# Reordering of the first-half key and query transposes in the latent-attention section, across TensorE, ScalarE and VectorE

A Trainium2 kernel in raw Bass, reviewed for correctness before it was run.

## The reference

~~~python
import jax, jax.numpy as jnp
from jax import lax
import numpy as np
import math
D_MODEL = 1024
BATCH = 1
SEQ = 256
DEPTH = 2
N_MIXERS = 2
N_CONV_LAYERS = (DEPTH + 1) // 2
N_MLA_LAYERS = DEPTH // 2
N_DENSE_LAYERS = (DEPTH + 1) // 2
N_MOE_LAYERS = DEPTH // 2
CONV_WIDTH = 3
N_HEADS = 8
QK_NOPE_DIM = 128
QK_ROPE_DIM = 64
QK_HEAD_DIM = QK_NOPE_DIM + QK_ROPE_DIM
V_HEAD_DIM = 128
Q_LORA_RANK = 384
KV_LORA_RANK = 256
ROPE_THETA = 10000.0
Q_BLOCK = 128
D_FF_DENSE = 2816
N_EXPERTS = 8
TOP_K = 2
D_FF_EXPERT = 2048
EPS = 1e-6
def rmsnorm(x, g):
    xf = x.astype(jnp.float32)
    y = xf * lax.rsqrt(jnp.mean(xf * xf, axis=-1, keepdims=True) + EPS)
    return (y * g.astype(jnp.float32)).astype(x.dtype)
def rope_tables(positions):
    inv_freq = ROPE_THETA ** (-jnp.arange(0, QK_ROPE_DIM, 2, dtype=jnp.float32) / QK_ROPE_DIM)
    ang = positions.astype(jnp.float32)[..., None] * inv_freq
    return jnp.cos(ang)[:, :, None, :], jnp.sin(ang)[:, :, None, :]
def apply_rope(x, cos, sin):
    x1, x2 = jnp.split(x, 2, axis=-1)
    cos = cos.astype(x.dtype)
    sin = sin.astype(x.dtype)
    return jnp.concatenate([x1 * cos - x2 * sin, x2 * cos + x1 * sin], axis=-1)
def short_conv_mixer(h, w_in, w_conv, w_out):
    seq = h.shape[1]
    b_gate, c_gate, u = jnp.split(h @ w_in, 3, axis=-1)
    v = c_gate * u
    vp = jnp.pad(v, ((0, 0), (CONV_WIDTH - 1, 0), (0, 0)))
    conv = vp[:, 0:seq] * w_conv[0]
    for k in range(1, CONV_WIDTH):
        conv = conv + vp[:, k:k + seq] * w_conv[k]
    return (b_gate * conv) @ w_out
def mla_mixer(h, cos, sin, w_down, q_a_norm, kv_a_norm, w_uq, w_ukv, q_norm, k_norm, w_o):
    bsz, seq, _ = h.shape
    down = h @ w_down
    c_q = rmsnorm(down[..., :Q_LORA_RANK], q_a_norm)
    c_kv = rmsnorm(down[..., Q_LORA_RANK:Q_LORA_RANK + KV_LORA_RANK], kv_a_norm)
    k_rope = down[..., Q_LORA_RANK + KV_LORA_RANK:]
    q = (c_q @ w_uq).reshape(bsz, seq, N_HEADS, QK_HEAD_DIM)
    kv = (c_kv @ w_ukv).reshape(bsz, seq, N_HEADS, QK_NOPE_DIM + V_HEAD_DIM)
    k_nope, v = kv[..., :QK_NOPE_DIM], kv[..., QK_NOPE_DIM:]
    k_rope_h = jnp.broadcast_to(k_rope[:, :, None, :], (bsz, seq, N_HEADS, QK_ROPE_DIM))
    k = jnp.concatenate([k_nope, k_rope_h], axis=-1)
    q = rmsnorm(q, q_norm)
    k = rmsnorm(k, k_norm)
    q = jnp.concatenate([q[..., :QK_NOPE_DIM], apply_rope(q[..., QK_NOPE_DIM:], cos, sin)], axis=-1)
    k = jnp.concatenate([k[..., :QK_NOPE_DIM], apply_rope(k[..., QK_NOPE_DIM:], cos, sin)], axis=-1)
    scale = QK_HEAD_DIM ** -0.5
    neg = jnp.finfo(jnp.float32).min
    outs = []
    for blk in range(seq // Q_BLOCK):
        s0 = blk * Q_BLOCK
        end = s0 + Q_BLOCK
        scores = jnp.einsum('bqhd,bkhd->bhqk', q[:, s0:end], k[:, :end]).astype(jnp.float32) * scale
        mask = jnp.arange(end)[None, :] <= (s0 + jnp.arange(Q_BLOCK))[:, None]
        p = jax.nn.softmax(jnp.where(mask, scores, neg), axis=-1).astype(v.dtype)
        outs.append(jnp.einsum('bhqk,bkhd->bqhd', p, v[:, :end]))
    o = jnp.concatenate(outs, axis=1).reshape(bsz, seq, N_HEADS * V_HEAD_DIM)
    return o @ w_o
def swiglu(h, w_gate, w_up, w_down):
    return (jax.nn.silu(h @ w_gate) * (h @ w_up)) @ w_down
def moe_swiglu(h, router, w_gate, w_up, w_down):
    bsz, seq, d = h.shape
    ht = h.reshape(bsz * seq, d)
    probs = jax.nn.softmax((ht @ router).astype(jnp.float32), axis=-1)
    vals, idx = lax.top_k(probs, TOP_K)
    wts = vals / jnp.sum(vals, axis=-1, keepdims=True)
    gates = jnp.einsum('tk,tke->te', wts, jax.nn.one_hot(idx, N_EXPERTS, dtype=jnp.float32)).astype(h.dtype)
    out = jnp.zeros_like(ht)
    for e in range(N_EXPERTS):
        out = out + gates[:, e:e + 1] * swiglu(ht, w_gate[e], w_up[e], w_down[e])
    return out.reshape(bsz, seq, d)
def first_inputs(seed: int = 0) -> dict:
    key = jax.random.key(seed)
    ks = jax.random.split(key, 24)
    f32 = jnp.float32
    res_scale = (2 * DEPTH) ** -0.5
    def w(k, shape, fan_in, extra=1.0):
        return jax.random.normal(k, shape, f32) * (fan_in ** -0.5) * extra
    def gain(k, shape):
        return 1.0 + 0.02 * jax.random.normal(k, shape, f32)
    x = jax.random.normal(ks[0], (BATCH, SEQ, D_MODEL), f32)
    start = jax.random.randint(ks[1], (BATCH, 1), 0, 4096, dtype=jnp.int32)
    positions = (start + jnp.arange(SEQ, dtype=jnp.int32)[None, :]).astype(jnp.int32)
    return {
        "x": x,
        "positions": positions,
        "norm_mix": gain(ks[2], (DEPTH, D_MODEL)),
        "norm_ffn": gain(ks[3], (DEPTH, D_MODEL)),
        "conv_w_in": w(ks[4], (N_CONV_LAYERS, D_MODEL, 3 * D_MODEL), D_MODEL),
        "conv_w": w(ks[5], (N_CONV_LAYERS, CONV_WIDTH, D_MODEL), CONV_WIDTH),
        "conv_w_out": w(ks[6], (N_CONV_LAYERS, D_MODEL, D_MODEL), D_MODEL, res_scale),
        "mla_w_down": w(ks[7], (N_MLA_LAYERS, D_MODEL, Q_LORA_RANK + KV_LORA_RANK + QK_ROPE_DIM), D_MODEL),
        "mla_q_a_norm": gain(ks[8], (N_MLA_LAYERS, Q_LORA_RANK)),
        "mla_kv_a_norm": gain(ks[9], (N_MLA_LAYERS, KV_LORA_RANK)),
        "mla_w_uq": w(ks[10], (N_MLA_LAYERS, Q_LORA_RANK, N_HEADS * QK_HEAD_DIM), Q_LORA_RANK),
        "mla_w_ukv": w(ks[11], (N_MLA_LAYERS, KV_LORA_RANK, N_HEADS * (QK_NOPE_DIM + V_HEAD_DIM)), KV_LORA_RANK),
        "mla_q_norm": gain(ks[12], (N_MLA_LAYERS, QK_HEAD_DIM)),
        "mla_k_norm": gain(ks[13], (N_MLA_LAYERS, QK_HEAD_DIM)),
        "mla_w_o": w(ks[14], (N_MLA_LAYERS, N_HEADS * V_HEAD_DIM, D_MODEL), N_HEADS * V_HEAD_DIM, res_scale),
        "ffn_w_gate": w(ks[15], (N_DENSE_LAYERS, D_MODEL, D_FF_DENSE), D_MODEL),
        "ffn_w_up": w(ks[16], (N_DENSE_LAYERS, D_MODEL, D_FF_DENSE), D_MODEL),
        "ffn_w_down": w(ks[17], (N_DENSE_LAYERS, D_FF_DENSE, D_MODEL), D_FF_DENSE, res_scale),
        "moe_router": w(ks[18], (N_MOE_LAYERS, D_MODEL, N_EXPERTS), D_MODEL),
        "moe_w_gate": w(ks[19], (N_MOE_LAYERS, N_EXPERTS, D_MODEL, D_FF_EXPERT), D_MODEL),
        "moe_w_up": w(ks[20], (N_MOE_LAYERS, N_EXPERTS, D_MODEL, D_FF_EXPERT), D_MODEL),
        "moe_w_down": w(ks[21], (N_MOE_LAYERS, N_EXPERTS, D_FF_EXPERT, D_MODEL), D_FF_EXPERT, res_scale),
    }
def first_block(x, positions, norm_mix, norm_ffn, conv_w_in, conv_w, conv_w_out,
              mla_w_down, mla_q_a_norm, mla_kv_a_norm, mla_w_uq, mla_w_ukv,
              mla_q_norm, mla_k_norm, mla_w_o, ffn_w_gate, ffn_w_up, ffn_w_down,
              moe_router, moe_w_gate, moe_w_up, moe_w_down):
    cos, sin = rope_tables(positions)
    for i in range(DEPTH):
        j = i // 2
        h = rmsnorm(x, norm_mix[i])
        if i % N_MIXERS == 0:
            x = x + short_conv_mixer(h, conv_w_in[j], conv_w[j], conv_w_out[j])
        else:
            x = x + mla_mixer(h, cos, sin, mla_w_down[j], mla_q_a_norm[j], mla_kv_a_norm[j],
                              mla_w_uq[j], mla_w_ukv[j], mla_q_norm[j], mla_k_norm[j], mla_w_o[j])
        h = rmsnorm(x, norm_ffn[i])
        if i % 2 == 0:
            x = x + swiglu(h, ffn_w_gate[j], ffn_w_up[j], ffn_w_down[j])
        else:
            x = x + moe_swiglu(h, moe_router[j], moe_w_gate[j], moe_w_up[j], moe_w_down[j])
    return x
DEPTH_2 = 1
HEAD_DIM = 64
A_Q_HEADS = 8
A_KV_HEADS = 2
A_GROUP = A_Q_HEADS // A_KV_HEADS
B_HEADS = 4
B_V_DIM = 2 * HEAD_DIM
A_Q = A_Q_HEADS * HEAD_DIM
A_KV = A_KV_HEADS * HEAD_DIM
B_QK = B_HEADS * 2 * HEAD_DIM
B_V = B_HEADS * B_V_DIM
MIX_WIDTH = A_Q + B_V
IN_WIDTH = A_Q + 2 * A_KV + 2 * B_QK + B_V
D_FF = 4 * D_MODEL
GRID_W = 64
REL_BUCKETS = 32
REL_MAX_DIST = 128
def rmsnorm_2(x, g):
    xf = x.astype(jnp.float32)
    y = xf * lax.rsqrt(jnp.mean(xf * xf, axis=-1, keepdims=True) + EPS)
    return (y * g.astype(jnp.float32)).astype(x.dtype)
def axial_rope_tables(seq_len, dtype):
    rows = seq_len // GRID_W
    row = jnp.broadcast_to(jnp.arange(rows)[:, None], (rows, GRID_W)).reshape(-1).astype(jnp.float32)
    col = jnp.broadcast_to(jnp.arange(GRID_W)[None, :], (rows, GRID_W)).reshape(-1).astype(jnp.float32)
    half = HEAD_DIM // 2
    inv_freq = 1.0 / (ROPE_THETA ** (jnp.arange(0, half, 2, dtype=jnp.float32) / half))
    ang_r = row[:, None] * inv_freq[None, :]
    ang_c = col[:, None] * inv_freq[None, :]
    return tuple(t.astype(dtype) for t in (jnp.cos(ang_r), jnp.sin(ang_r), jnp.cos(ang_c), jnp.sin(ang_c)))
def rope_rotate(x, cos, sin):
    x1, x2 = jnp.split(x, 2, axis=-1)
    c = cos[None, :, None, :]
    s = sin[None, :, None, :]
    return jnp.concatenate([x1 * c - x2 * s, x2 * c + x1 * s], axis=-1)
def apply_axial_rope(x, tables):
    cr, sr, cc, sc = tables
    xr, xc = jnp.split(x, 2, axis=-1)
    return jnp.concatenate([rope_rotate(xr, cr, sr), rope_rotate(xc, cc, sc)], axis=-1)
def t5_bucket(rel):
    nb = REL_BUCKETS // 2
    max_exact = nb // 2
    ret = (rel > 0).astype(jnp.int32) * nb
    n = jnp.abs(rel)
    nf = jnp.maximum(n, 1).astype(jnp.float32)
    large = max_exact + (jnp.log(nf / max_exact) / math.log(REL_MAX_DIST / max_exact) * (nb - max_exact)).astype(jnp.int32)
    large = jnp.minimum(large, nb - 1)
    return ret + jnp.where(n < max_exact, n, large)
def gqa_axial_attention(q, k, v):
    B, S = q.shape[0], q.shape[1]
    nblk = S // Q_BLOCK
    scale = HEAD_DIM ** -0.5
    qb = q.reshape(B, nblk, Q_BLOCK, A_KV_HEADS, A_GROUP, HEAD_DIM).transpose(1, 0, 3, 4, 2, 5)
    kt = k.transpose(0, 2, 1, 3)
    vt = v.transpose(0, 2, 1, 3)
    def block(qblk):
        s = jnp.einsum('bkgqd,bksd->bkgqs', qblk, kt).astype(jnp.float32) * scale
        p = jax.nn.softmax(s, axis=-1)
        return jnp.einsum('bkgqs,bksd->bkgqd', p.astype(vt.dtype), vt)
    o = lax.map(block, qb)
    return o.transpose(1, 0, 4, 2, 3, 5).reshape(B, S, A_Q)
def differential_attention(q, k, v, lam, rel_bias):
    B, S = q.shape[0], q.shape[1]
    nblk = S // Q_BLOCK
    scale = HEAD_DIM ** -0.5
    qb = q.reshape(B, nblk, Q_BLOCK, B_HEADS, 2, HEAD_DIM).transpose(1, 0, 3, 4, 2, 5)
    kt = k.transpose(0, 2, 3, 1, 4)
    vt = v.transpose(0, 2, 1, 3)
    starts = jnp.arange(nblk, dtype=jnp.int32) * Q_BLOCK
    k_pos = jnp.arange(S, dtype=jnp.int32)
    lam32 = lam.astype(jnp.float32)
    def block(args):
        qblk, start = args
        q_pos = start + jnp.arange(Q_BLOCK, dtype=jnp.int32)
        bucket = t5_bucket(k_pos[None, :] - q_pos[:, None])
        bias = rel_bias[bucket].astype(jnp.float32).transpose(2, 0, 1)
        s = jnp.einsum('bhcqd,bhcsd->bhcqs', qblk, kt).astype(jnp.float32) * scale + bias[None, :, None]
        p = jax.nn.softmax(s, axis=-1)
        attn = p[:, :, 0] - lam32 * p[:, :, 1]
        return jnp.einsum('bhqs,bhse->bhqe', attn.astype(vt.dtype), vt)
    o = lax.map(block, (qb, starts))
    return o.transpose(1, 0, 3, 2, 4).reshape(B, S, B_HEADS, B_V_DIM)
def second_inputs(seed: int = 0) -> dict:
    key = jax.random.key(seed)
    ks = jax.random.split(key, 20)
    f32 = jnp.float32
    nrm = lambda k, shape, s: jax.random.normal(k, shape, f32) * s
    return {
        "x": nrm(ks[0], (BATCH, SEQ, D_MODEL), 1.0),
        "attn_norm_g": 1.0 + nrm(ks[1], (DEPTH_2, D_MODEL), 0.05),
        "w_in": nrm(ks[2], (DEPTH_2, D_MODEL, IN_WIDTH), D_MODEL ** -0.5),
        "a_q_norm_g": 1.0 + nrm(ks[3], (DEPTH_2, HEAD_DIM), 0.05),
        "a_k_norm_g": 1.0 + nrm(ks[4], (DEPTH_2, HEAD_DIM), 0.05),
        "b_q_norm_g": 1.0 + nrm(ks[5], (DEPTH_2, HEAD_DIM), 0.05),
        "b_k_norm_g": 1.0 + nrm(ks[6], (DEPTH_2, HEAD_DIM), 0.05),
        "lambda_q1": nrm(ks[7], (DEPTH_2, HEAD_DIM), 0.1),
        "lambda_k1": nrm(ks[8], (DEPTH_2, HEAD_DIM), 0.1),
        "lambda_q2": nrm(ks[9], (DEPTH_2, HEAD_DIM), 0.1),
        "lambda_k2": nrm(ks[10], (DEPTH_2, HEAD_DIM), 0.1),
        "b_subln_g": 1.0 + nrm(ks[11], (DEPTH_2, B_V_DIM), 0.05),
        "rel_bias": nrm(ks[12], (REL_BUCKETS, B_HEADS), 0.5),
        "w_out": nrm(ks[13], (DEPTH_2, MIX_WIDTH, D_MODEL), MIX_WIDTH ** -0.5),
        "mlp_norm_g": 1.0 + nrm(ks[14], (DEPTH_2, D_MODEL), 0.05),
        "w_up": nrm(ks[15], (DEPTH_2, D_MODEL, D_FF), D_MODEL ** -0.5),
        "w_down": nrm(ks[16], (DEPTH_2, D_FF, D_MODEL), D_FF ** -0.5),
    }
def second_block(x, attn_norm_g, w_in, a_q_norm_g, a_k_norm_g, b_q_norm_g, b_k_norm_g,
              lambda_q1, lambda_k1, lambda_q2, lambda_k2, b_subln_g, rel_bias,
              w_out, mlp_norm_g, w_up, w_down):
    B, S, _ = x.shape
    rope_tables = axial_rope_tables(S, x.dtype)
    split_pts = np.cumsum([A_Q, A_KV, A_KV, B_QK, B_QK])[:].tolist()
    for l in range(DEPTH_2):
        h = rmsnorm_2(x, attn_norm_g[l])
        proj = jnp.einsum('bsd,de->bse', h, w_in[l])
        qa, ka, va, qb, kb, vb = jnp.split(proj, split_pts, axis=-1)
        qa = rmsnorm_2(qa.reshape(B, S, A_Q_HEADS, HEAD_DIM), a_q_norm_g[l])
        ka = rmsnorm_2(ka.reshape(B, S, A_KV_HEADS, HEAD_DIM), a_k_norm_g[l])
        qa = apply_axial_rope(qa, rope_tables).reshape(B, S, A_KV_HEADS, A_GROUP, HEAD_DIM)
        ka = apply_axial_rope(ka, rope_tables)
        va = va.reshape(B, S, A_KV_HEADS, HEAD_DIM)
        out_a = gqa_axial_attention(qa, ka, va)
        lambda_init = 0.8 - 0.6 * math.exp(-0.3 * l)
        lam = (jnp.exp(jnp.sum(lambda_q1[l].astype(jnp.float32) * lambda_k1[l].astype(jnp.float32)))
               - jnp.exp(jnp.sum(lambda_q2[l].astype(jnp.float32) * lambda_k2[l].astype(jnp.float32)))
               + lambda_init)
        qb = rmsnorm_2(qb.reshape(B, S, B_HEADS, 2, HEAD_DIM), b_q_norm_g[l])
        kb = rmsnorm_2(kb.reshape(B, S, B_HEADS, 2, HEAD_DIM), b_k_norm_g[l])
        vb = vb.reshape(B, S, B_HEADS, B_V_DIM)
        ob = differential_attention(qb, kb, vb, lam, rel_bias)
        out_b = (rmsnorm_2(ob, b_subln_g[l]) * (1.0 - lambda_init)).reshape(B, S, B_V)
        mixed = jnp.concatenate([out_a, out_b], axis=-1)
        x = x + jnp.einsum('bse,ed->bsd', mixed, w_out[l])
        h = rmsnorm_2(x, mlp_norm_g[l])
        u = jnp.einsum('bsd,df->bsf', h, w_up[l])
        u = jnp.square(jax.nn.relu(u))
        x = x + jnp.einsum('bsf,fd->bsd', u, w_down[l])
    return x
def setup_inputs(seed=0):
    out = dict(first_inputs(seed))
    for name, value in second_inputs(seed + 1).items():
        if name != "x":
            out[name + "_2"] = value
    return out
def reference(
    x, positions, norm_mix, norm_ffn, conv_w_in, conv_w, conv_w_out, mla_w_down, mla_q_a_norm,
    mla_kv_a_norm, mla_w_uq, mla_w_ukv, mla_q_norm, mla_k_norm, mla_w_o, ffn_w_gate, ffn_w_up,
    ffn_w_down, moe_router, moe_w_gate, moe_w_up, moe_w_down, attn_norm_g_2, w_in_2,
    a_q_norm_g_2, a_k_norm_g_2, b_q_norm_g_2, b_k_norm_g_2, lambda_q1_2, lambda_k1_2,
    lambda_q2_2, lambda_k2_2, b_subln_g_2, rel_bias_2, w_out_2, mlp_norm_g_2, w_up_2, w_down_2,
):
    x = first_block(
        x, positions, norm_mix, norm_ffn, conv_w_in, conv_w, conv_w_out, mla_w_down,
        mla_q_a_norm, mla_kv_a_norm, mla_w_uq, mla_w_ukv, mla_q_norm, mla_k_norm, mla_w_o,
        ffn_w_gate, ffn_w_up, ffn_w_down, moe_router, moe_w_gate, moe_w_up, moe_w_down,
    )
    return second_block(
        x, attn_norm_g_2, w_in_2, a_q_norm_g_2, a_k_norm_g_2, b_q_norm_g_2, b_k_norm_g_2,
        lambda_q1_2, lambda_k1_2, lambda_q2_2, lambda_k2_2, b_subln_g_2, rel_bias_2, w_out_2,
        mlp_norm_g_2, w_up_2, w_down_2,
    )
_drawn_inputs = setup_inputs
def setup_inputs(seed=0):
    import zlib
    import numpy as np
    out = dict(_drawn_inputs(seed))
    spreads = {}
    factors = {'mla_q_a_norm': 8.0,
     'mla_kv_a_norm': 5.695,
     'mla_q_norm': 8.0,
     'mla_k_norm': 7.214,
     'a_q_norm_g_2': 8.0,
     'a_k_norm_g_2': 8.0,
     'b_k_norm_g_2': 10.461,
     'lambda_q1_2': 8.717,
     'lambda_k2_2': 24.414,
     'b_q_norm_g_2': 2.696,
     'b_subln_g_2': 5.709,
     'mlp_norm_g_2': 2.717}
    for name, (base, spread) in spreads.items():
        noise = np.random.default_rng([zlib.crc32(name.encode()), seed]).standard_normal(out[name].shape)
        drawn = base * np.exp(spread * noise) if base else spread * noise
        out[name] = __import__('jax').numpy.asarray(drawn.astype(out[name].dtype))
    for name, factor in factors.items():
        out[name] = (out[name] * factor).astype(out[name].dtype)
    return out
~~~

## The kernel before

This version passed the check below.

Parts that the change does not touch are left out, as marked.

~~~python
from contextlib import ExitStack
import numpy as np
import concourse.bass as bass
from concourse import mybir
F32 = mybir.dt.float32
F32R = mybir.dt.float32r
I32 = mybir.dt.int32
U32 = mybir.dt.uint32
ALU = mybir.AluOpType
ACT = mybir.ActivationFunctionType
AX = mybir.AxisListType
P = 128
D = 1024
TOK = 256
NT = TOK // P
KD = D // P
EPS = 1e-6
UNIT = 1024
WIDE = 512
RAW = 6
SPLIT = 6
ROUND = 2 * RAW
NH = 8
NOPE, ROPE, VD = 128, 64, 128
QH = NOPE + ROPE
QR, KVR = 384, 256
HD = 64
AQ, AKV, BQK, BV = 512, 128, 512, 512
IN2 = AQ + 2 * AKV + 2 * BQK + BV
NB2 = 4
BUCKETS = 32
LAMBDA0 = 0.8 - 0.6 * 1.0
FF1, FFE, FF2, NE = 2816, 2048, 4096, 8
FG = 256
CAP = P
FM = 512
NF2 = FF2 // FM
MORE = 2 * TOK // (CAP + 1)
U_IN = 0
U_OUT = U_IN + 24
U_FF1 = U_OUT + 8
U_DOWN = U_FF1 + 6 * (FF1 // FG)
U_UQ = U_DOWN + 6
U_WO = U_UQ + 10
U_MOE = U_WO + 8
# ... lines 46 to 48 left out
U_END = U_FF2 + 8 * (FF2 // FM)
TOTAL = U_END + 2
R0, KA, QA0, VA, KB, QB0, VB = (U_UQ + n for n in (0, 2, 3, 5, 6, 7, 9))
HALVED = (R0 + 1, QA0 + 1, QB0 + 1)
WO_UNITS = ((0, 0), (0, 1), (1, 0), (1, 1), (2, 0), (3, 0), (2, 1), (3, 1))
DONE_FF1 = NT * (FF1 // FG)
DONE_MOE = DONE_FF1 + NE * (FFE // FG)
CONV_CHUNKS = (2, 4, 0, 3, 5, 1)
IN2_CHUNKS = (1, 0, 2, 3)
COLS = {}
_at = 0
for _name, _n in (("mix0", 8), ("ffn0", 8), ("mix1", 8), ("ffn1", 8), ("attn2", 8), ("mlp2", 8), ("qa", 3), ("kva", 2),
                  ("qn", 1), ("kn", 1), ("conv", 24), ("bq", 1), ("bk", 1), ("sub", 1), ("router", 64)):
    COLS[_name] = _at
    _at += _n
NCOLS = _at
ROWS = {}
# ... lines 66 to 69 left out
NROWS = _at
FIXED = {}
# ... lines 72 to 76 left out
NFIXED = _at
TWO_PI = 2.0 * np.pi
PI_A = 6.28125
PI_B = float(np.float32(np.round((TWO_PI - PI_A) * 2.0 ** 21) / 2.0 ** 21))
PI_C = float(TWO_PI - PI_A - PI_B)
ROUNDER = 1.5 * 2.0 ** 23
PI_IN = 3.1415925
def build(nc, x_in, pos_in, weights, cols_in, rows_in, fixed_in, onehot_in, relb_in, out):
    ctx = ExitStack()
    with ctx:
        def sb(name, shape, dt=F32):
            return ctx.enter_context(nc.sbuf_tensor(name, shape, dt))
        sems = {}
        def sem(name):
            if name not in sems:
                sems[name] = ctx.enter_context(nc.semaphore(name))
# ... lines 93 to 104 left out
        ebuf = sb("ebuf", [P, NT, WIDE])
        hbuf = sb("hbuf", [P, NT, WIDE])
        cols = sb("cols", [P, NCOLS])
        rows = sb("rows", [P, NROWS])
# ... lines 109 to 135 left out
        bank = [ctx.enter_context(nc.psum_tensor(f"bank{i}", [P, WIDE], F32)) for i in range(8)]
        scratch = nc.dram_tensor("bias_scratch", (NB2 * P + 1, WIDE), F32).ap()
# ... lines 138 to 141 left out
        relh, rell = (v[0:BUCKETS, 2:4, :].rearrange("p a (h n) -> p (a h) n", h=2) for v in (hth, htl))
        rel_rows = (act[:, 0, 3072:3584], act[:, 1, 3072:3584], hbuf[:, 0, :], hbuf[:, 1, :])
        NORMS = ("mix0", "ffn0", "mix1", "ffn1", "attn2", "mlp2")
        def nth(tag):
            return NORMS.index(tag)
        ADDED = {"ffn0": "out_r", "mix1": "f1_r", "ffn1": "wo_r", "mlp2": "out2_r"}
        GATED = ("ffn0", "mlp2")
# ... lines 149 to 167 left out
        def bank_end(k, n):
            return min(k // 2 * 2 + 2, n)
        qn = act[:, :, 0:1024].rearrange("p t (h d) -> p t h d", h=NH)
        qr = act[:, :, 1024:1536].rearrange("p t (h d) -> p t h d", h=NH)
        kn = act[:, :, 1536:2560].rearrange("p t (h d) -> p t h d", h=NH)
        vn = act[:, :, 2560:3584].rearrange("p t (h d) -> p t h d", h=NH)
        down = wide[:, 0:NT * 704].rearrange("p (t n) -> p t n", t=NT)
# ... lines 175 to 297 left out
        def _(pe):
# ... lines 299 to 339 left out
            def ffn(tag, c0, nf, U, loops, width, nd, i0, f0=0, nt=NT, early=None, late=None, done=0, rows_ready=None,
# ... lines 341 to 350 left out
                def turn(fc, fv):
                    for t in range(nt):
                        pe.wait_ge(sem(tag + "_h"), done + nt * fc + t + 1 + fv * nt)
                        for j in range(nj):
                            last = nc.tensor.transpose(bank[2 + t][:, j * P:(j + 1) * P], hbuf[:, t, j * P:(j + 1) * P], ident)
                        last.then_inc(sem(tag + "_hT"), 1)
                def down_step(c, i, j, t, n, start, stop, last=False):
# ... lines 358 to 493 left out
            def q_chunk(c, banks):
                product(c, 0, (0, 1), WIDE, banks, 0, 2)
                product(c + 1, 0, (2,), WIDE, banks, 0, 2)
            def kv_chunk(c, banks):
                product(c, 0, (0, 1), WIDE, banks, 0, 1, slot=lambda k: 3 + k)
            def turn_four(o, src, at):
                for m in range(2):
                    for t in range(NT):
                        last = nc.tensor.transpose(o[:, m * 256 + t * P:m * 256 + (t + 1) * P],
                                                   src[:, t, at + m * P:at + (m + 1) * P], ident)
                last.then_inc(sem("qk_T"), 1)
            def turn_q_rope(half, o):
                pe.wait_ge(sem("qr_ready"), half + 1)
                turn_four(o, xn, half * 256)
            def turn_q(half, m, o):
                pe.wait_ge(sem("qn_c"), 2 * half + 2)
                turn_four(o, act, half * 512 + m * 256)
            def turn_k(half, m, o):
                pe.wait_ge(sem("k_ready"), half + 1)
                turn_four(o, act, 1536 + half * 512 + m * 256)
            def turn_k_rope(half, o):
                pe.wait_ge(sem("k_ready"), half + 1)
                turn_four(o, xn, 512 + half * 256)
            def scores(h):
                if h >= 2:
                    pe.wait_ge(sem("head_nm"), h - 1)
                r0 = (h % 2) * 64
                for qb, (a, n) in enumerate(((0, P), (P, 2 * P))):
                    o = bank[4 + h % 2][:, a:a + n]
                    mm(o, qnT[:, h, qb * P:(qb + 1) * P], knT[:, h, 0:n], start=True, stop=False)
                    last = mm(o, qrT[r0:r0 + 64, h // 2, qb * P:(qb + 1) * P], krT[r0:r0 + 64, h // 2, 0:n],
                              start=False, stop=True)
                last.then_inc(sem("head_S"), 1)
            def turn_p(h):
                pe.wait_ge(sem("head_p"), h + 1)
                if h >= 1:
                    pe.wait_ge(sem("head_pT"), h)
                for j in range(3):
                    last = nc.tensor.transpose(bank[6][:, j * P:(j + 1) * P], ebuf[:, h % 2, j * P:(j + 1) * P], ident)
                last.then_inc(sem("head_PT"), 1)
            def values(h):
                pe.wait_ge(sem("head_pT"), h + 1)
                if h >= 1:
                    pe.wait_ge(sem("head_ol"), h)
                a = (h % 2) * 256
                mm(bank[7][:, a:a + P], vn[:, 0, h, :], hbuf[:, h % 2, 0:P], start=True, stop=True)
                mm(bank[7][:, a + P:a + 256], vn[:, 0, h, :], hbuf[:, h % 2, P:256], start=True, stop=False)
                mm(bank[7][:, a + P:a + 256], vn[:, 1, h, :], hbuf[:, h % 2, 256:384], start=False, stop=True)\
                    .then_inc(sem("head_O"), 1)
            def wo(u, ks=(0, 1)):
                pair, n = WO_UNITS[u]
                pe.wait_ge(sem("head_ol"), 2 * pair + 2)
                pe.wait_ge(lo_done, U_WO + u + 1)
                for k in ks:
                    for t in range(NT):
                        h, l = xt(oslot(2 * pair + k), t)
                        last = mm3(bank[2 * n + t][:, :], h, l, (U_WO + u) % SPLIT, slice(k * WIDE, (k + 1) * WIDE),
                                   pair + k == 0, 2 * pair + k == KD - 1)
                if 1 in ks:
                    last.then_inc(unit_used, 1)
            pe.wait_ge(sem("lora_l"), 3)
            q_chunk(R0, (bank[4], bank[6]))
            pe.wait_ge(sem("down_c"), 4)
            turn_lora(4)
            pe.wait_ge(sem("lora_l"), 5)
            kv_chunk(KA, (bank[5], bank[7]))
            q_chunk(QA0, bank[0:2])
            kv_chunk(VA, bank[2:4])
            pe.wait_ge(sem("r_c"), 2)
            turn_q_rope(0, bank[4])
            turn_q(0, 0, bank[6])
            kv_chunk(KB, bank[0:2])
            pe.wait_ge(sem("qkT_a"), 1)
            turn_q(0, 1, bank[4])
            turn_k(0, 0, bank[5])
            turn_k(0, 1, bank[7])
            pe.wait_ge(sem("qkT_d"), 1)
            turn_k_rope(0, bank[6])
            pe.wait_ge(sem("qkT_a"), 3)
            pe.wait_ge(sem("qkT_d"), 3)
            scores(0)
            scores(1)
            pe.wait_ge(sem("v_c"), 2)
            product(QB0, 0, (0, 1), WIDE, bank[2:4], 0, 2)
            turn_p(0)
            scores(2)
            values(0)
            product(QB0 + 1, 0, (2,), WIDE, bank[2:4], 0, 2)
            turn_p(1)
            scores(3)
            values(1)
            pe.wait_ge(sem("k_ready"), 2)
            kv_chunk(VB, bank[0:2])
            turn_p(2)
            pe.wait_ge(sem("qn_c"), 3)
            turn_q_rope(1, bank[2])
            turn_q(1, 0, bank[3])
            values(2)
            turn_p(3)
            pe.wait_ge(sem("v_c"), 4)
            turn_q(1, 1, bank[0])
            turn_k(1, 0, bank[1])
            values(3)
            pe.wait_ge(sem("qkT_a"), 4)
            turn_k(1, 1, bank[2])
            pe.wait_ge(sem("qkT_d"), 4)
            turn_k_rope(1, bank[3])
            pe.wait_ge(sem("qkT_a"), 6)
            pe.wait_ge(sem("qkT_d"), 6)
            scores(4)
            scores(5)
            wo(0)
            turn_p(4)
            scores(6)
            values(4)
            wo(1)
            turn_p(5)
            scores(7)
            values(5)
            wo(2)
            turn_p(6)
            wo(3)
            values(6)
            turn_p(7)
            wo(4)
            values(7)
            wo(6, (0,))
            wo(5)
            wo(6, (1,))
            turn_half("ffn1", 0, 4)
            wo(7)
            def route(ks):
                for k in ks:
                    for x_part in (xth, xtl):
                        last = mm(bank[0][0:2 * NE, 0:TOK], rw[:, k, :], x_part[:, k, :], start=(k == 0 and x_part is xth),
                                  stop=(k == KD - 1 and x_part is xtl))
                return last
            keep_busy(bank[1], 4)
            pe.wait_ge(sem("rt_l"), 1)
            pe.wait_ge(sem("norm_l"), KD * nth("ffn1") + 4)
            route(range(0, 4))
            turn_half("ffn1", 1, 6)
            keep_busy(bank[1], 8)
            pe.wait_ge(sem("norm_l"), KD * nth("ffn1") + KD)
            route(range(4, 8)).then_inc(sem("rt_L"), 1)
            fold = fixed[0:2 * NE, FIXED["fold"]:FIXED["fold"] + NE]
            pe.wait_ge(sem("rt_Lc"), 1)
            for t in range(NT):
                last = mm(bank[1][:, t * NE:(t + 1) * NE], ebuf[0:2 * NE, 0, t * P:(t + 1) * P], fold, start=True, stop=True)
# ... lines 643 to 689 left out
            with pe.If(passes > 0):
# ... lines 691 to 695 left out
                with pe.Fori(0, passes) as v:
# ... lines 697 to 701 left out
                    for f in range(8):
# ... lines 703 to 708 left out
                        for j in range(2):
                            last = nc.tensor.transpose(bank[2][:, j * P:(j + 1) * P], hbuf[:, 0, j * P:(j + 1) * P], ident)
                        last.then_inc(sem("o_hT"), 1)
                        pe.wait_ge(sem("o_hc"), v * 8 + f + 1)
# ... lines 713 to 778 left out
            def turn_b(h):
# ... lines 780 to 786 left out
                for kb in range(2):
                    for qb in range(2):
                        last = nc.tensor.transpose(bank[6][:, kb * 256 + qb * P:kb * 256 + (qb + 1) * P],
                                                   hbuf[:, 0, qb * 256 + kb * P:qb * 256 + (kb + 1) * P], ident)
                last.then_inc(sem("b_PT"), 1)
            def values_b(h):
# ... lines 793 to 795 left out
                for qb in range(2):
                    for kb in range(2):
                        last = mm(bank[7][:, qb * P:(qb + 1) * P], hbuf[:, 1, kb * 256 + qb * P:kb * 256 + (qb + 1) * P],
                                  act[:, kb, 1792 + h * P:1792 + (h + 1) * P], start=(kb == 0), stop=(kb == 1))
                last.then_inc(sem("b_O"), 1)
# ... lines 801 to 947 left out
        def _(sc):
            A = nc.scalar.activation
# ... lines 950 to 1100 left out
                A(down[:, t, 0:WIDE], bank[4 + 2 * t][:, :], ACT.Copy, scale=nrs[:, t:t + 1]).then_inc(sem("down_c"), 1)
            def lora_hi(k):
                sc.wait_ge(sem("lora_T"), 4 if k < 4 else 5)
                A(xth[:, k, :], bank[k // 2][:, (k % 2) * 256:(k % 2 + 1) * 256], ACT.Copy,
                  scale=col("qa", k) if k < 3 else col("kva", k - 3)).then_inc(sem("lora_hi"), 1)
            follow(U_DOWN + 4, 1, 0)
            for k in range(4):
                lora_hi(k)
            for t in range(NT):
                sc.wait_ge(sem("down_c"), t + 1)
                A(xn[:, t, 0:QR], down[:, t, 0:QR], ACT.Square, accum_out=ss[:, t:t + 1]).then_inc(sem("lora_ss"), 1)
            follow(U_DOWN + 5, 1, 0)
            for t in range(NT):
                A(down[:, t, WIDE:704], bank[5 + 2 * t][:, 0:192], ACT.Copy, scale=nrs[:, t:t + 1]).then_inc(sem("down_c"), 1)
            for t in range(NT):
                sc.wait_ge(sem("down_c"), 3 + t)
                A(xn[:, t, QR:QR + KVR], down[:, t, QR:QR + KVR], ACT.Square, accum_out=ss[:, NT + t:NT + t + 1])\
                    .then_inc(sem("lora_ss"), 1)
            lora_hi(4)
            def evac_q(half, banks):
                for t in range(NT):
                    A(act[:, t, 512 * half:512 * (half + 1)], banks[t][:, :], ACT.Copy).then_inc(sem("qn_c"), 1)
            def square_q(half):
                if half:
                    sc.wait_ge(sem("q_red"), 2)
                else:
                    sc.wait_ge(sem("kr_done"), 1)
                for t in range(NT):
                    sc.wait_ge(sem("qn_c"), 2 * half + t + 1)
                    A(qsq[:, t, :, :], qn[:, t, 4 * half:4 * half + 4, :], ACT.Square).then_inc(sem("q_sq"), 1)
            def square_k(half, banks):
                if half:
                    sc.wait_ge(sem("k_red"), 1)
                for t in range(NT):
                    A(ksq[:, t, :, :], banks[t][:, :].rearrange("p (h d) -> p h d", h=4), ACT.Square).then_inc(sem("k_sq"), 1)
            def evac_v(half, banks):
                sc.wait_ge(sem("lora_rs"), 1)
                for t in range(NT):
                    A(act[:, t, 2560 + 512 * half:2560 + 512 * (half + 1)], banks[t][:, :], ACT.Copy,
                      scale=rs[:, 50 + t:51 + t]).then_inc(sem("v_c"), 1)
            def evac_turned(lot, at, o, gain=None):
                sc.wait_ge(sem("qk_T"), lot)
                g = {"scale": col(gain)} if gain else {}
                A(wide[:, at:at + WIDE], o[:, :], ACT.Copy, **g).then_inc(sem("qkT_a"), 1)
            def exps(h):
                sc.wait_ge(sem("head_nm"), h + 1)
                b = h % 2
                for qb, (a, n) in enumerate(((0, P), (P, 2 * P))):
                    A(ebuf[:, b, a:a + n], ebuf[:, b, a:a + n], ACT.Exp, scale=-1.0, bias=stat[:, 2 * b + qb:2 * b + qb + 1],
                      accum_out=stat[:, 4 + 2 * b + qb:5 + 2 * b + qb]).then_inc(sem("head_e"), 1)
            def copy_p(h):
                sc.wait_ge(sem("head_PT"), h + 1)
                if h >= 2:
                    sc.wait_ge(sem("head_O"), h - 1)
                A(hbuf[:, h % 2, 0:384], bank[6][:, 0:384], ACT.Copy).then_inc(sem("head_pT"), 1)
            def out_hi(h):
                sc.wait_ge(sem("head_O"), h + 1)
                A(xth[:, oslot(h), :], bank[7][:, (h % 2) * 256:(h % 2 + 1) * 256], ACT.Copy).then_inc(sem("head_oh"), 1)
            follow(R0, 2, 0)
            for t in range(NT):
                A(act[:, t, 1024:1536], bank[4 + 2 * t][:, :], ACT.Copy).then_inc(sem("r_c"), 1)
            for t in range(NT):
                sc.wait_ge(sem("r_c"), t + 1)
                A(xn[:, t, 0:512], act[:, t, 1024:1536], ACT.Square).then_inc(sem("q_sq"), 1)
            follow(KA, 1, 0)
            square_k(0, (bank[5], bank[7]))
            follow(QA0, 2, 0)
            evac_q(0, bank[0:2])
            square_q(0)
            evac_turned(1, 4096, bank[4])
            evac_v(0, bank[2:4])
            follow(VA, 1, 0)
            evac_turned(3, 512, bank[4], "qn")
            evac_turned(5, 2560, bank[7], "kn")
            square_k(1, bank[0:2])
            follow(KB, 1, 0)
            exps(0)
            exps(1)
            follow(QB0, 1, 0)
            copy_p(0)
            out_hi(0)
            exps(2)
            copy_p(1)
            follow(QB0 + 1, 1, 0)
            evac_q(1, bank[2:4])
            square_q(1)
            out_hi(1)
            exps(3)
            copy_p(2)
            evac_v(1, bank[0:2])
            evac_turned(7, 4608, bank[2])
            out_hi(2)
            copy_p(3)
            sc.wait_ge(sem("q_red"), 3)
            evac_turned(9, 1536, bank[0], "qn")
            out_hi(3)
            evac_turned(11, 3584, bank[2], "kn")
            follow(VB, 1, 0)
            exps(4)
            exps(5)
            follow(U_WO, 1, 0)
            copy_p(4)
            out_hi(4)
            exps(6)
            follow(U_WO + 1, 1, 0)
            copy_p(5)
            out_hi(5)
            exps(7)
            follow(U_WO + 2, 1, 0)
            copy_p(6)
            follow(U_WO + 3, 1, 0)
            out_hi(6)
            copy_p(7)
            out_hi(7)
            follow(U_WO + 4, 1, 0)
            A(rw[:, :, 0:NE], cols[:, COLS["router"]:COLS["router"] + 64].rearrange("p (k n) -> p k n", k=KD), ACT.Copy)\
                .then_inc(sem("rt_h"), 1)
            follow(U_WO + 5, 1, 0)
            squares("ffn1", 0)
            follow(U_WO + 6, 1, 0)
            turned_hi("ffn1", 0, 4)
            follow(U_WO + 7, 1, 0)
            squares("ffn1", 1)
            turned_hi("ffn1", 1, 6)
            rs_ready("ffn1")
            sc.wait_ge(sem("rt_L"), 1)
            A(ebuf[0:2 * NE, 0, 0:TOK], bank[0][0:2 * NE, 0:TOK], ACT.Copy).then_inc(sem("rt_Lc"), 1)
            A(xn[:, 1, :], x[:, 1, :], ACT.Copy, scale=nrs[:, 1:2]).then_inc(sem("norm_xn"), 1)
            sc.wait_ge(sem("rt_d"), 1)
            A(small[:, 64:66], small[:, 62:64], ACT.Exp).then_inc(sem("rt_e"), 1)
            def gathered(lot):
                for k in range(KD):
                    if k % 4 == 0:
                        sc.wait_ge(sem("moe_g"), lot * 2 + k // 4 + 1)
                    A(xth[:, k, 0:CAP], bank[6 + k // 4][:, (k % 4) * P:(k % 4) * P + CAP], ACT.Copy, scale=col("ffn1", k))\
                        .then_inc(sem("moe_gh"), 1)
            def turned_sel(e):
                sc.wait_ge(sem("moe_selT"), e + 1)
                A(selt[0:CAP, :], bank[5][0:CAP, 0:TOK], ACT.Copy).then_inc(sem("moe_selc"), 1)
            def outputs(e, n):
                if n == 0:
                    sc.wait_ge(sem("moe_y"), e + 1)
                else:
                    sc.wait_ge(unit_used, U_MOE + 48 + 48 * e)
# ... lines 1245 to 1342 left out
            def copy_b(h):
                sc.wait_ge(sem("b_PT"), h + 1)
                if h >= 1:
                    sc.wait_ge(sem("b_O"), h)
                A(hbuf[:, 1, :], bank[6][:, :], ACT.Copy).then_inc(sem("b_pT"), 1)
            def squares_b(h):
                sc.wait_ge(sem("b_O"), h + 1)
# ... lines 1350 to 1431 left out
            def mlp_hi(f):
                sc.wait_ge(sem("ff_h"), DONE_MOE + f + 1)
                A(mlp_turned(f)[0][:, 0:4, :], hbuf[:, :, :].rearrange("p a (j n) -> p (a j) n", n=TOK), ACT.Copy)\
                    .then_inc(sem("ff_hTh"), 1)
            def mlp_cross(f):
# ... lines 1437 to 1450 left out
        def _(dv):
            V = nc.vector
# ... lines 1453 to 1497 left out
            def ffn(tag, c0, nf, U, loops, width, nd, i0, f0=0, nt=NT, early=None, late=None, done=0, leave=None):
                nj = width // P
                ug = 4
                def evac(fc, fv, b=0):
                    for t in range(nt):
                        dv.wait_ge(sem(tag + "_e"), done + nt * fc + t + 1 + fv * nt)
                        if nd == 2:
                            step = sem(tag + "_s")
                            m = P if nt == NT else CAP
                            e, g, u, h = ebuf[0:m, t, 0:FG], bank[b + t][0:m, 0:FG], bank[b + t][0:m, FG:2 * FG], hbuf[0:m, t, 0:FG]
                            by = nrs[:, 2 * NT + t:2 * NT + t + 1] if nt == NT else 0.5
                            V.scalar_tensor_tensor(out=e, in0=e, scalar=1.0, in1=g, op0=ALU.add, op1=ALU.mult).then_inc(step, 1)
# ... lines 1510 to 1512 left out
                        else:
                            V.tensor_tensor(hbuf[:, t, :], ebuf[:, t, :], ebuf[:, t, :], ALU.mult).then_inc(sem(tag + "_h"), 1)
                def turned(fc, fv, last=False):
                    hi, lo, j0 = turned_into(nd, last)
# ... lines 1517 to 1691 left out
            def r_sums():
# ... lines 1693 to 1695 left out
                dv.wait_ge(sem("q_red"), 1)
            def rotate_q(half, buf):
                h0 = 4 * half
                dv.wait_ge(sem("r_c"), 2)
# ... lines 1700 to 1711 left out
                    r = V.tensor_scalar(kr1[:, t, :], kr1[:, t, :], sst[:, 50 + t:51 + t], rs[:, 50 + t:51 + t], ALU.mult, ALU.mult)
                    link(r) if t else mark(r)
                link(V.tensor_tensor(low[:, 0:2], low[:, 0:2], sst[:, 50:52], ALU.mult))
            def k_sums(half):
                c = 16 + 8 * half
                dv.wait_ge(sem("k_sq"), 2 * half + 2)
                V.tensor_reduce(ss[:, c:c + 8].rearrange("p (t h) -> p t h", t=NT), ksq, AX.X, ALU.add).then_inc(sem("k_red"), 1)
                dv.wait_ge(sem("k_red"), half + 1)
                for t in range(NT):
                    V.tensor_scalar(sst[:, c + 4 * t:c + 4 * t + 4], ss[:, c + 4 * t:c + 4 * t + 4], 1.0 / QH, low[:, t:t + 1],
                                    ALU.mult, ALU.add).then_inc(sem("k_ms"), 1)
            def k_scaled(half, banks):
                dv.wait_ge(sem("k_rs"), half + 1)
                rk = rs[:, 16 + 8 * half:24 + 8 * half].rearrange("p (t h) -> p t h", t=NT)[:, :, :, None]
                for t in range(NT):
                    mark(V.tensor_tensor(kn[:, t, 4 * half:4 * half + 4, :], banks[t][:, :].rearrange("p (h d) -> p h d", h=4),
                                         rk[:, t, :, :].to_broadcast((P, 4, NOPE)), ALU.mult))
                to = xn[:, :, 512:1024].rearrange("p t (h d) -> p t h d", h=NH)[:, :, 4 * half:4 * half + 4, :]
                link(V.tensor_tensor(to, kr1[:, :, None, :].to_broadcast((P, NT, 4, 64)), rk.to_broadcast((P, NT, 4, 64)), ALU.mult))
                dv.sem_inc(sem("k_ready"), 1)
            def q_sums(half):
                c = 8 * half
                r = ss[:, 32:48].rearrange("p (t h) -> p t h", t=NT)[:, :, 4 * half:4 * half + 4]
                n = ss[:, 48 + c:56 + c].rearrange("p (t h) -> p t h", t=NT)
                dv.wait_ge(sem("q_sq"), 4 + 2 * half)
                V.tensor_reduce(n, qsq, AX.X, ALU.add).then_inc(sem("q_red"), 1)
                dv.wait_ge(sem("q_red"), half + 2)
                link(V.tensor_tensor(n, n, r, ALU.add))
                for t in range(NT):
                    V.tensor_scalar(sst[:, c + 4 * t:c + 4 * t + 4], ss[:, 48 + c + 4 * t:52 + c + 4 * t], low[:, 2 + t:3 + t], None,
                                    ALU.add).then_inc(sem("q_ms"), 1)
            def q_scales(half):
                dv.wait_ge(sem("q_rs"), half + 1)
                link(V.tensor_scalar(rs[:, 8 * half:8 * half + 8], rs[:, 8 * half:8 * half + 8], -1.0, None, ALU.mult))
            def evac_turned(lot, at, o, gain=None):
                dv.wait_ge(sem("qk_T"), lot)
                if gain:
                    V.tensor_scalar(wide[:, at:at + WIDE], o[:, :], col(gain), None, ALU.mult).then_inc(sem("qkT_d"), 1)
                else:
                    V.tensor_copy(wide[:, at:at + WIDE], o[:, :]).then_inc(sem("qkT_d"), 1)
            def row_max(h):
                b = h % 2
                dv.wait_ge(sem("head_S"), h + 1)
                if h >= 2:
                    dv.wait_ge(sem("head_PT"), h - 1)
                for qb, (a, n) in enumerate(((0, P), (P, 2 * P))):
                    c = 8 * (h // 4) + 4 * qb + h % 4
                    r = V.tensor_tensor_reduce(out=ebuf[:, b, a:a + n], in0=bank[4 + b][:, a:a + n], in1=maskt[:, a:a + n],
                                               scale=rs[:, c:c + 1], scalar=3.0e38, op0=ALU.add, op1=ALU.min,
                                               accum_out=stat[:, 2 * b + qb:2 * b + qb + 1])
                    if qb == 0:
                        mark(r)
                    else:
                        r.then_inc(sem("head_nm"), 1)
            def weigh(h):
                b = h % 2
                dv.wait_ge(sem("head_e"), 2 * h + 2)
                link(V.reciprocal(stat[:, 8:10], stat[:, 4 + 2 * b:6 + 2 * b]))
                mark(V.tensor_scalar(ebuf[:, b, 0:P], ebuf[:, b, 0:P], stat[:, 8:9], None, ALU.mult))
                V.tensor_scalar(ebuf[:, b, P:384], ebuf[:, b, P:384], stat[:, 9:10], None, ALU.mult).then_inc(sem("head_p"), 1)
                dv.wait_ge(sem("head_p"), h + 1)
            def out_lo(h):
                dv.wait_ge(sem("head_oh"), h + 1)
                V.tensor_tensor(xtl[:, oslot(h), :], bank[7][:, (h % 2) * 256:(h % 2 + 1) * 256], f32(xth[:, oslot(h), :]),
                                ALU.subtract).then_inc(sem("head_ol"), 1)
            follow(R0, 2, 0)
            low_scales()
            r_sums()
            k_sums(0)
            rotate_q(0, ebuf)
            rotate_q(1, hbuf)
            k_scaled(0, (bank[5], bank[7]))
            evac_turned(2, 0, bank[6], "qn")
            q_sums(0)
            evac_turned(4, 2048, bank[5], "kn")
            evac_turned(6, 5120, bank[6])
            q_scales(0)
            row_max(0)
            k_sums(1)
            row_max(1)
            weigh(0)
            weigh(1)
            follow(KA, 1, 0)
            k_scaled(1, bank[0:2])
            row_max(2)
            out_lo(0)
            follow(QA0, 1, 0)
            weigh(2)
            row_max(3)
            out_lo(1)
            q_sums(1)
            weigh(3)
            follow(QA0 + 1, 1, 0)
            q_scales(1)
            out_lo(2)
            evac_turned(8, 1024, bank[3], "qn")
            evac_turned(10, 3072, bank[1], "kn")
            out_lo(3)
            evac_turned(12, 5632, bank[3])
            follow(VA, 1, 0)
            row_max(4)
            row_max(5)
            weigh(4)
            weigh(5)
            follow(KB, 1, 0)
            follow(QB0, 1, 0)
            row_max(6)
            out_lo(4)
            follow(QB0 + 1, 1, 0)
            weigh(6)
            follow(VB, 1, 0)
            row_max(7)
            out_lo(5)
            follow(U_WO, 1, 0)
            weigh(7)
            follow(U_WO + 1, 2, 0)
            out_lo(6)
            follow(U_WO + 3, 1, 0)
            out_lo(7)
            follow(U_WO + 4, 1, 0)
            dv.wait_ge(sem("rt_h"), 1)
            V.tensor_tensor(rw[:, :, NE:2 * NE], cols[:, COLS["router"]:COLS["router"] + 64].rearrange("p (k n) -> p k n", k=KD),
                            f32(rw[:, :, 0:NE]), ALU.subtract).then_inc(sem("rt_l"), 1)
            link(V.memset(ones, 1.0))
            link(V.memset(gates[:, :, :], 0.0))
            link(V.memset(f32(selt[:, :]), 0.0))
            link(V.memset(chosen[:, :, :], 0.0))
            link(V.memset(place[:, :, :], 0.0))
            dv.wait_ge(unit_used, U_WO + 6)
            add_half(0, bank[0:2], ADDED["ffn1"])
            follow(U_WO + 5, 2, 0)
            turned_lo("ffn1", range(0, 4), 4)
            dv.wait_ge(unit_used, U_WO + 8)
            add_half(1, bank[2:4], ADDED["ffn1"])
            follow(U_WO + 7, 1, 0)
            turned_lo("ffn1", range(4, 8), 6)
            dv.wait_ge(sem("norm_rs"), nth("ffn1") + 1)
            V.tensor_scalar(xn[:, 0, :], x[:, 0, :], nrs[:, 0:1], None, ALU.mult)
            lg, top, fi, first, second = (small[:, 16 * n:16 * (n + 1)].rearrange("p (t n) -> p t n", t=NT) for n in (0, 1, 2, 5, 6))
            io = fixed[:, None, FIXED["iota"]:FIXED["iota"] + 8].to_broadcast((P, NT, NE))
            dv.wait_ge(sem("rt_S"), 1)
            link(V.tensor_tensor(lg, bank[1][:, 0:2 * NE].rearrange("p (t n) -> p t n", t=NT),
                                 nrs[:, 0:NT, None].to_broadcast((P, NT, NE)), ALU.mult))
            for t in range(NT):
                r = V.max(top[:, t, :], lg[:, t, :])
                link(r) if t else mark(r)
            for t in range(NT):
# ... lines 1859 to 1944 left out
            with dv.If(passes > 0):
                dv.wait_ge(sem("moe_go"), 4 * NE - 4)
                with dv.Fori(0, passes) as v:
# ... lines 1948 to 1957 left out
                    for f in range(8):
                        g, u, h = bank[0][:, 0:FG], bank[0][:, FG:2 * FG], hbuf[:, 0, 0:FG]
                        dv.wait_ge(sem("o_e"), v * 8 + f + 1)
                        V.scalar_tensor_tensor(out=ebuf[:, 0, 0:FG], in0=ebuf[:, 0, 0:FG], scalar=1.0, in1=g, op0=ALU.add,
# ... lines 1962 to 1983 left out
            C = fixed[:, FIXED["ctab"]:FIXED["ctab"] + 128].rearrange("p (t d) -> p t d", t=NT)
            S = fixed[:, FIXED["stab"]:FIXED["stab"] + 128].rearrange("p (t a r d) -> p t a r d", t=NT, a=2, r=2)
# ... lines 1986 to 2007 left out
            def keys_a():
                k = act[:, :, 512:640].rearrange("p t (h d) -> p t h d", d=HD)
                sw = hbuf[:, 0, 0:256].rearrange("p (t h d) -> p t h d", t=NT, h=2)
                swapped(sw, k, 1, 2)
                link(V.tensor_tensor(k, k, sw, ALU.add))
# ... lines 2013 to 2067 left out
            def mix(h):
# ... lines 2069 to 2077 left out
                for qb in range(2):
                    e = act[:, h % 2, 2304 + qb * 256:2304 + (qb + 1) * 256]
                    f = act[:, h % 2, 2816 + qb * 256:2816 + (qb + 1) * 256]
                    r = V.scalar_tensor_tensor(out=hbuf[:, 0, qb * 256:(qb + 1) * 256], in0=f,
                                               scalar=small[:, 114 + qb:115 + qb], in1=e, op0=ALU.mult, op1=ALU.add)
                    if qb == 0:
# ... lines 2084 to 2178 left out
            def mlp_h(f):
# ... lines 2180 to 2184 left out
                dv.wait_ge(sem("ff_e"), DONE_MOE + f + 1)
                V.scalar_tensor_tensor(out=hbuf[:, :, :], in0=ebuf[:, :, :], scalar=0.0, in1=ebuf[:, :, :], op0=ALU.max,
                                       op1=ALU.mult).then_inc(sem("ff_h"), 1)
            def mlp_lo(f):
                hi, lo = mlp_turned(f)
                dv.wait_ge(sem("ff_hTh"), DONE_MOE + f + 1)
                V.tensor_tensor(lo[:, 0:4, :], hbuf[:, :, :].rearrange("p a (j n) -> p (a j) n", n=TOK), f32(hi[:, 0:4, :]),
                                ALU.subtract).then_inc(sem("ff_hTl"), 1)
            for f in range(NF2):
# ... lines 2194 to 2203 left out
def weight_stream(w):
# ... lines 2205 to 2234 left out
    for c, m in ((R0, uq[:, :, NOPE:]), (QA0, uq[:, 0:4, :NOPE]), (QB0, uq[:, 4:8, :NOPE])):
        m = m.reshape(QR, WIDE)
        pairs(c, m[0:256])
        units[c + 1, :, 0:WIDE] = m[256:384]
    for c, m in ((KA, ukv[:, 0:4, :NOPE]), (VA, ukv[:, 0:4, NOPE:]), (KB, ukv[:, 4:8, :NOPE]), (VB, ukv[:, 4:8, NOPE:])):
        pairs(c, m.reshape(KVR, WIDE))
    for u, (pair, n) in enumerate(WO_UNITS):
# ... lines 2242 to 2253 left out
def shape_tables():
# ... lines 2255 to 2272 left out
    f[0:2 * NE, FIXED["fold"]:FIXED["fold"] + NE] = np.tile(np.eye(NE), (2, 1))
# ... lines 2274 to 2279 left out
def kernel(**inputs):
# ... lines 2281 to 2302 left out
    args = [nc.dram_tensor(k, v.shape, mybir.dt.from_np(v.dtype), kind="ExternalInput").ap() for k, v in arrays.items()]
    out = nc.dram_tensor("out_dram", (TOK, D), F32, kind="ExternalOutput").ap()
# ... lines 2305 to 2308 left out
~~~

## The change

The change brings forward the transposes of the first four heads' keys, so that banks 5 and 7 are turned as soon as the scaled keys exist. The KB projection moves behind the last transpose of that half. ScalarE and VectorE take the renumbered lots in the new order. VectorE also postpones the second rope rotation, which only the later heads need, so that the first scores can start sooner.

~~~diff
--- before.py
+++ after.py
@@ -561,15 +561,15 @@
             kv_chunk(VA, bank[2:4])
             pe.wait_ge(sem("r_c"), 2)
             turn_q_rope(0, bank[4])
             turn_q(0, 0, bank[6])
-            kv_chunk(KB, bank[0:2])
+            turn_k(0, 0, bank[5])
+            turn_k(0, 1, bank[7])
             pe.wait_ge(sem("qkT_a"), 1)
             turn_q(0, 1, bank[4])
-            turn_k(0, 0, bank[5])
-            turn_k(0, 1, bank[7])
             pe.wait_ge(sem("qkT_d"), 1)
             turn_k_rope(0, bank[6])
+            kv_chunk(KB, bank[0:2])
             pe.wait_ge(sem("qkT_a"), 3)
             pe.wait_ge(sem("qkT_d"), 3)
             scores(0)
             scores(1)
@@ -1167,12 +1167,12 @@
             follow(QA0, 2, 0)
             evac_q(0, bank[0:2])
             square_q(0)
             evac_turned(1, 4096, bank[4])
+            evac_turned(4, 2560, bank[7], "kn")
+            evac_turned(5, 512, bank[4], "qn")
             evac_v(0, bank[2:4])
             follow(VA, 1, 0)
-            evac_turned(3, 512, bank[4], "qn")
-            evac_turned(5, 2560, bank[7], "kn")
             square_k(1, bank[0:2])
             follow(KB, 1, 0)
             exps(0)
             exps(1)
@@ -1778,14 +1778,14 @@
             low_scales()
             r_sums()
             k_sums(0)
             rotate_q(0, ebuf)
-            rotate_q(1, hbuf)
             k_scaled(0, (bank[5], bank[7]))
             evac_turned(2, 0, bank[6], "qn")
+            evac_turned(3, 2048, bank[5], "kn")
             q_sums(0)
-            evac_turned(4, 2048, bank[5], "kn")
             evac_turned(6, 5120, bank[6])
+            rotate_q(1, hbuf)
             q_scales(0)
             row_max(0)
             k_sums(1)
             row_max(1)
~~~

## The check

The check is the build for the chip, then a run in the instruction-level simulator with its race detector on. The run must end, and the outputs must be finite and agree with the reference within bounds. The ways it can end:

A. it passes
B. a data race: two accesses to the same memory (SBUF, PSUM or DRAM) that nothing orders, a PSUM bank conflict among them
C. a semaphore race: a wait that different increments can meet, or an increment or clear that is not ordered with a wait and can change what the wait sees
D. deadlock or hang: instructions wait on each other for ever, whether the build finds the cycle, the simulator stops, or the run times out
E. NaN or inf turns up in an output or on the way
F. wrong values: finite, but they differ from the reference by more than the check allows
G. a read of memory that was never written or still holds another tile's data, or an access out of bounds
H. the build refuses the kernel: no space, an operand or instruction that the hardware rules do not allow, or a check of the builder such as low-precision accumulation
I. the chip stops the program with an error

## The review, before the run

**Lot numbers.** TensorE now increments `qk_T` in this order:
- 1: q rope, bank 4
- 2: q, bank 6
- 3: k, bank 5
- 4: k, bank 7
- 5: q, bank 4
- 6: k rope, bank 6

ScalarE takes 1, 4 and 5 from banks 4, 7 and 4. VectorE takes 2, 3 and 6 from banks 6, 5 and 6. Destinations and gains match: 2560 "kn", 512 "qn", 2048 "kn". `qkT_a` and `qkT_d` still reach 3 each before `scores(0)`, and the later thresholds of 4 and 6 still hold. Safe.

**Bank reuse among transposes.** Bank 4 is rewritten after `qkT_a` 1 and bank 6 after `qkT_d` 1. Banks 5 and 7 are rewritten after `k_ready` 1, which follows both `square_k(0)` (through `k_sq`) and `k_scaled(0)`. Safe.

**Deadlock.** VectorE's lot 3 needs `k_scaled(0)`, which precedes it. ScalarE's lot 4 needs `k_ready`, which depends on no later ScalarE work in the shown code. `q_sums(0)` needs `q_sq` 4, issued before `evac_turned(1, ...)`. KB's weights come from the unchanged `follow(R0, 2, 0)`. No cycle found.

**Moved rotation.** `rotate_q(1, hbuf)` appears to write the second rope half, which is read only after `qr_ready` 2. The next ScalarE write of `hbuf`, `copy_p(0)`, comes after `head_p` 1 from `weigh(0)`, later on VectorE. Where `qsq` and `ksq` lie is not shown. The `q_red` 3 wait before the lot that writes 1536 suggests that `qsq` lies in the second-half area of `wide`, away from 2048. Probably safe.

**KB product in banks 0 and 1, the least trusted place.** The writer is `kv_chunk(KB, bank[0:2])`. Its write after `evac_q(0)` is ordered, because `turn_q(0, 0, ...)` waits for `qn_c` 2. The first reader is ScalarE's `square_k(1, bank[0:2])`. Its only own wait is `sc.wait_ge(sem("k_red"), 1)`, and that is about the first half's sums. `follow(KB, 1, 0)` stands after the read.

Before the change, the read was covered indirectly. ScalarE passed `evac_turned(3, ...)` and `evac_turned(5, ...)` first, and TensorE issued lots 3 and 5 after KB. Waiting for `qk_T` 3 therefore proved that KB was finished.

After the change, the highest lot ScalarE has waited for is 5. TensorE issues lot 5, then lot 6, and only then KB. `qk_T` ≥ 5 says nothing about KB.

The remaining waits between lot 5 and `square_k(1)` are these:
- `evac_v(0, ...)` waits for `lora_rs`, which belongs to an earlier stage.
- `follow(VA, 1, 0)` should wait for unit VA to be used. VA is U_UQ+5 and KB is U_UQ+6.

`follow` is hidden, but it cannot wait one unit further. `follow(QB0, 1, 0)` precedes `copy_p(0)`. TensorE reaches QB0+1 only after `values(0)`, which needs `head_pT` 1 from that same `copy_p(0)`. A one-unit lookahead would have hung the version that passed.

So ScalarE's squares of banks 0 and 1 and TensorE's KB matmuls into them have no order. The time margin is thin as well. ScalarE runs one evacuation, two value copies and a weight split, while TensorE runs a transpose lot and the KB matmuls. An early read would square QA0's leftovers and corrupt the second-half key norms. An overlapping read meets the bank × quadrant collision described on the Trainium skill's PSUM page. VectorE's `k_scaled(1, ...)` is not exposed: `row_max(0)` before it waits for `head_S` 1, which TensorE raises after KB.

**Other checks.** Shapes, dtypes and allocations do not change. The banks hold finite old data, so an early read brings no NaN and no never-written memory. Single-producer semaphores stay single-producer. A race detector should report the unordered PSUM pair before any value comparison.

A 5%, B 85%, C 1%, D 3%, E 0.5%, F 4%, G 1%, H 0.3%, I 0.2%.

Forecast: B

## The result

The version failed with a data race.

~~~text
PsumBankConflict: PSUM bank conflict (core 0): Activation READ(bank0) and the earlier PE WRITE(bank0) both use PSUM bank 0, partitions 0-31, and nothing orders them: the earlier instruction is PE instruction #1507 and engine Activation is only synchronized with PE instructions through #1494. Two engines may not access one 2048-byte PSUM bank within the same 32-partition quadrant at the same time, reads included and whether or not their bytes overlap (here partitions 0-127 on PE and 0-127 on Activation): the bank is one single-ported RAM per partition and the hardware does not arbitrate. On trn2 the NEFF runs to completion and NRT reports TRAINIUM_NC_ERROR_TYPE_PSUM_COLLISION (NRT_EXEC_COMPLETED_WITH_ERR, code 1004), a colliding read can return corrupted data and a colliding Activation or DVE write is mostly dropped; measured for every pairing of a PE write, an Activation read or write and a DVE read or write in one block, clean across quadrants and across banks. Order the two with a semaphore wait, or put them on different banks. (neuron-cc's scheduler fences such pairs, in a pass concourse does not run; Tile serializes the accesses to each PSUM bank.)
Prior Instruction I-1484 :  PE Matmult out=[dt.float32@bank0_set:[[512, 128], [1, 512]]] in=[dt.float32r@wh_set+2560:[[6144, 128], [1, 512]], dt.float32r@xt2_set+3072:[[4096, 128], [1, 128]]] start_tensor_calc=False stop_tensor_calc=True tile_size=(128, 128) tile_position=(0, 0) 
Current Instruction I-4954 : ACT Activation wait:S[k_red]>=1 out=[dt.float32@wide_set+3072:[[6144, 128], [1, 512]]] in=[dt.float32@bank0_set:[[512, 128], [1, 512]], 0, 1, 0] func=ActivationFunctionType.Square  update:S[k_sq]++1
~~~

## The repair

A later version passed the same check. Against the failing version:

~~~diff
--- before.py
+++ after.py
@@ -1166,18 +1166,19 @@
             square_k(0, (bank[5], bank[7]))
             follow(QA0, 2, 0)
             evac_q(0, bank[0:2])
             square_q(0)
             evac_turned(1, 4096, bank[4])
             evac_turned(4, 2560, bank[7], "kn")
             evac_turned(5, 512, bank[4], "qn")
             evac_v(0, bank[2:4])
             follow(VA, 1, 0)
+            sc.wait_ge(unit_used, KB + 1)
             square_k(1, bank[0:2])
             follow(KB, 1, 0)
             exps(0)
             exps(1)
             follow(QB0, 1, 0)
             copy_p(0)
             out_hi(0)
             exps(2)
             copy_p(1)
~~~

## Why

**The fault.** ScalarE's `square_k(1, bank[0:2])` reads banks 0 and 1, which TensorE fills in `kv_chunk(KB, bank[0:2])`. The only wait inside `square_k` for the second half is `sc.wait_ge(sem("k_red"), 1)`. VectorE raises that semaphore after it reduces the first half's squares, so it carries nothing about KB. The call that follows unit KB, `follow(KB, 1, 0)`, stands after the read.

**Why the older version was ordered.** There TensorE ran KB before the transposes counted as lots 3 and up. ScalarE waited for lots 3 and 5 before `square_k(1, ...)`. KB's matmuls were therefore finished, although no line said so.

**What the change did.** On TensorE, `kv_chunk(KB, bank[0:2])` moved behind lot 6, `turn_k_rope(0, bank[6])`. On ScalarE the highest lot waited for before the read is still 5, from `evac_turned(5, 512, bank[4], "qn")`. TensorE increments for lot 5, then turns lot 6, then runs KB. The waits that remain on the way, in `evac_v(0, ...)` and `follow(VA, 1, 0)`, do not reach KB: the tool found ScalarE synchronized with TensorE only up to an instruction before the write.

**The message.** The read is a `Square` of bank 0 with `wait:S[k_red]>=1` and an update of `k_sq`, which is the `t = 0` trip of `square_k(1, ...)`.

The write takes its weights at `wh_set+2560` in rows of 6144, which is slot 2 if the slots are 1024 wide. U_DOWN is 98, U_UQ is 104 and KB is 110, and 110 mod 6 is 2. R0, 104, shares that slot but is sent to banks 4 and 6. The write is therefore KB's.

The gap also fits. Suppose #1494 is lot 5's last transpose. Lot 6 adds four transposes, up to #1498. If KB issues three matmuls for each pair of `k` and `t`, with `t` inside as in `wo`, its last write to bank 0 is the ninth, #1507. The body of `product` is left out, so this count is consistent rather than proved.

The message reports a missing order. It does not show that the two accesses overlapped in time, nor whether the values came out wrong.

**The repair.** The one added line is `sc.wait_ge(unit_used, KB + 1)`, directly before the read. In the shown `wo`, a unit's last matmul carries `last.then_inc(unit_used, 1)`. VectorE likewise waits for `unit_used` at `U_WO + 6` and `U_WO + 8` before adding banks. The value KB + 1 therefore means that unit KB, counted from zero, is finished. This covers bank 1 as well as bank 0.

VectorE's `k_scaled(1, bank[0:2])` needs no added wait: `row_max(0)` before it waits for `head_S` 1, which TensorE raises after KB.

This is a cure, because the wait is on the producer's own completion. The new position of KB, the renumbered lots and the delayed `rotate_q(1, hbuf)` all stay as the change left them, and that version passed. They were not faults in themselves.

The evidence does not settle how close the two accesses came in time. Moving KB back ahead of lot 3 would also restore an order, but that was not run.

## On a chip

Harm is possible on a chip. The Trainium skill's PSUM page states that a TensorE write and a ScalarE read of one bank and quadrant at the same time raise an error status and mostly give the reader wrong data; by the code, a read before KB's matmuls would square what QA0 left in the banks. Whether the accesses meet there depends on timing that nothing shown measures.

## The review in hindsight

The review named the fault and chose the right letter. The deciding step was to ask what proved that KB was done, rather than whether the lot numbers matched: "TensorE issues lot 5, then lot 6, and only then KB. `qk_T` ≥ 5 says nothing about KB." The tool agrees: ScalarE is synchronized with TensorE only through #1494, and the write is #1507.

The second step that held was bounding the hidden `follow`. A wait one unit further at `follow(QB0, 1, 0)` would have made ScalarE wait for QB0+1, which TensorE reaches only after `values(0)`, itself waiting for `copy_p(0)`. That deadlock would have stopped the version that passed, so `follow(VA, 1, 0)` could not be covering KB. The review also saw that VectorE's later read is ordered by another wait. No real flaw appears in the steps that led to the forecast.

## What to carry to other kernels

When work moves on one engine, list each consumer of its output and find the wait that proves this producer finished. A wait on a shared counter says nothing about what its engine issues after that count, so an unrelated step's wait may have been the only guard, and moving the producer past that count removes it. Renumbering the lots correctly does not restore the order. For each engine that reads the result, check that some wait before each read depends on the completion of the producer's last write to the bytes or bank that it reads.
